# A change to a kernel

A Trainium2 kernel in raw Bass. Each change is traced through the code before it is run; then its result is given, and at the end why.

## The inputs

From the reference program:

~~~python
D_MODEL = 1024
BATCH = 1
SEQ = 1024
DEPTH = 1
GLA_HEADS = 4
GLA_DK = 64
GLA_DV = 128
GLA_QK_WIDTH = GLA_HEADS * GLA_DK
GLA_WIDTH = GLA_HEADS * GLA_DV
GATE_RANK = 16
GATE_NORMALIZER = 16.0
CHUNK = 64
CONV_WIDTH = D_MODEL // 2
CONV_GROUPS = 8
CONV_K = 3
MIX_WIDTH = GLA_WIDTH + CONV_WIDTH
D_FF = int(math.ceil(8 * D_MODEL / 3 / 256) * 256)
NORM_EPS = 1e-6
COL_Q = GLA_QK_WIDTH
COL_K = GLA_QK_WIDTH
COL_V = GLA_WIDTH
COL_G = GLA_WIDTH
COL_A = GATE_RANK
COL_CB = CONV_WIDTH
COL_CC = CONV_WIDTH
COL_CH = CONV_WIDTH
IN_COLS = COL_Q + COL_K + COL_V + COL_G + COL_A + COL_CB + COL_CC + COL_CH
CHUNK_2 = 128
A_WIDTH = D_MODEL
A_GROUPS = 8
A_GROUP_DIM = A_WIDTH // A_GROUPS
N_HEADS = 16
HEAD_DIM = 64
B_WIDTH = N_HEADS * HEAD_DIM
DILATED_PATTERNS = ((128, 1), (512, 4), (2048, 16))
BLOCK = 128
N_BRANCHES = 2
EPS = 1e-6
NEG_INF = -1e30
IN_COLS_2 = 3 * A_WIDTH + 4 * B_WIDTH + N_BRANCHES * D_MODEL
_drawn_inputs = setup_inputs
def setup_inputs(seed=0):
    out = dict(first_inputs(seed))
    for name, value in second_inputs(seed + 1).items():
        if name != "x":
            out[name + "_2"] = value
    return out
def setup_inputs(seed=0):
    import zlib
    import numpy as np
    out = dict(_drawn_inputs(seed))
    spreads = {}
    factors = {'b_gate': 8.0,
     'gla_norm_g': 6.447,
     'norm2_g': 4.673,
     'norm_f_g': 2.711,
     'b_s_2': 8.289,
     'g_v_2': 24.472}
    for name, (base, spread) in spreads.items():
        noise = np.random.default_rng([zlib.crc32(name.encode()), seed]).standard_normal(out[name].shape)
        drawn = base * np.exp(spread * noise) if base else spread * noise
        out[name] = __import__('jax').numpy.asarray(drawn.astype(out[name].dtype))
    for name, factor in factors.items():
        out[name] = (out[name] * factor).astype(out[name].dtype)
    return out
~~~

## The kernel

This version passes the check below. Parts that the changes do not touch are left out, as marked.

~~~python
import concourse.bass as bass
from concourse import mybir
from contextlib import ExitStack
import numpy as np
P = 128
D = 1024
S = 1024
KT = D // P
HALF = 512
EPS = 1e-6
GLA_HEADS, DK, DV, CHUNK, RANK = 4, 64, 128, 64, 16
NCH = S // CHUNK
# ... lines 13 to 22 left out
U_GU, TILES, DIRECT, DUOS = 33, 22, 6, 19
# ... lines 24 to 125 left out
def steps(text, before=True, done=True, head=True, first=True):
# ... lines 127 to 145 left out
def two_blocks(nc, xT, weights, vecs, gate_up, mix_w, mix_b, dist, logm, ident, out):
# ... lines 147 to 150 left out
    with ctx:
# ... lines 152 to 163 left out
        WK = place("work", [20, S])
# ... lines 165 to 211 left out
        SBG = place("att_b_gate", S, f32, wk + 17 * 4096)
        GAB = place("att_gates", [2, S], f32, wk + 18 * 4096)
        XV, XHV, XLV = (t[:].rearrange("p (j e) s -> p e j s", e=2) for t in (XR, XH, XL))
        TX = place("x_sums_split", [3, 2, 4, HALF], f32r, wk)
        WRB = place("w_raw_b", [2, KT, P], f32, wk + 12 * 4096)
        WS = place("w_sums", [4, 4, P], f32, wk + 14 * 4096)
        GATE = WK[:, 16]
        UB = place("p1_p6", HALF, f32, wk + 19 * 4096)
        XSUM = place("x_sum", [4, HALF], f32, wk + 18 * 4096)
        B7, B5, B1, B6 = 2, 3, 0, 1
        ONE, TWO = WK[:, 16], WK[:, 17]
        VTOK, AVSUM = WK[:, 18], WK[:, 18]
        MIXES = place("mix_slices", [2, 2, P], f32, wk + 19 * 4096 + 2048)
        RIGHT_IN = place("x_even_right", [4, HALF], f32, wk + 4 * 4096)
        R1 = WK[:, 19]
        WKR = place("work_split", [20, S], f32r, wk)
        RAW_UP = place("gate_up_w", 2 * P, f32, wk + 14 * 4096, rows=6 * RANK)
        A_SPLIT = place("a_split", S, f32r, wk + 13 * 4096, rows=6 * RANK)
        GSQ_RAW, GSQ_HI, GSQ_LO = WK[:, 0], WKR[:, 18], WKR[:, 0]
        MIX_H = [WKR[:, t] for t in (9, 10, 11, 12, 2, 3, 4, 7)]
        MIX_L = [WKR[:, t] for t in (0, 1, U_V, U_V + 1, 13, 14, 15, 19)]
        PBS = [PB0, PB1]
        def psum(name, shape):
            return ctx.enter_context(nc.psum_tensor(name, shape, f32))
        PD = psum("dense", [P, 2, S])
        PA = psum("aux", [P, 4, HALF])
        def dram(name, n):
            return nc.dram_tensor(name, (n, P, S), f32, kind="Internal").ap()
        d_x, d_qkv, d_mix = dram("kept_x", KT), dram("kept_qkv", 3 * KT), dram("kept_mixed", KT)
        d_x2, d_m = dram("kept_x2", KT), dram("kept_m", TILES)
        d_ya, d_yb = dram("kept_ya", KT), dram("kept_yb", KT)
        d_ga, d_gb = dram("kept_ga", KT), dram("kept_gb", KT)
        d_r1 = dram("kept_r1", 1)
        d_right = nc.dram_tensor("kept_right", (P, 4, HALF), f32, kind="Internal").ap()
        def sem(name):
            return ctx.enter_context(nc.semaphore(name))
        x_in = [sem(f"x_in{k}") for k in range(KT)]
        vec_in, tab_in, gat_in = sem("vec_in"), sem("tab_in"), [sem("gat_in0"), sem("gat_in1")]
        consts = sem("consts")
        w_raw = [sem("w_raw0"), sem("w_raw1")]
        w_first, w_lo_first = sem("w_first"), sem("w_lo_first")
        w_hi, w_lo, mm_done, evac = sem("w_hi"), sem("w_lo"), sem("mm_done"), sem("evac")
        xh, x_ready = sem("xh"), sem("x_ready")
        sq, acc, ss, rr, rt = sem("sq"), sem("acc"), sem("ss"), sem("rr"), sem("rt")
        dg, spr, rs = sem("diagonal"), sem("spread"), sem("rstd_there")
        a_there, last_half = sem("a_there"), sem("last_half")
        sp_r1, r1_in, x_sc = sem("sp_r1"), sem("r1_in"), sem("x_scaled")
        sp_right, right_in = sem("sp_right"), sem("right_in")
        cv, conv_out = sem("dve_step"), sem("conv_out")
        s_t, m_t, mh, m_ready = sem("silu_done"), sem("m_t"), sem("mh"), sem("m_ready")
        z_mm, z_abs, z_add, ga, gd = sem("z_mm"), sem("z_abs"), sem("z_add"), sem("gla_act"), sem("gla_dve")
        g_tp, g_tc, kv_mm, st_c = sem("g_tp"), sem("g_tc"), sem("kv_mm"), sem("state_c")
        g_const, sc_mm, sc_cp, sc_sel, o_mm = sem("g_const"), sem("sc_mm"), sem("sc_cp"), sem("sc_sel"), sem("o_mm")
        o_cp, o_sq, o_ss, o_rr, o_rs = sem("o_cp"), sem("o_sq"), sem("o_ss"), sem("o_rr"), sem("o_rs")
        o_rd, o_lo = sem("o_rd"), sem("o_lo")
        a_hi, a_lo, g_up = sem("a_hi"), sem("a_lo"), sem("gate_up_split")
        g_silu, g_out, q_put = sem("g_silu"), sem("g_out"), sem("q_put")
        av_t, av_g, avn, v_tp, v_tc, mix_mm, mixed = (sem(n) for n in
            ("av_t", "av_g", "avn", "v_tp", "v_tc", "mix_mm", "mixed"))
        w_sel = sem("w_sel")
        sp_x, sp_mx, sp_t = sem("sp_x"), [sem(f"sp_mx{n}") for n in range(KT // 2)], [sem("sp_t0"), sem("sp_t1")]
        au_g, mx_upd = sem("au_g"), sem("mx_upd")
        q_in, k_in, v_in, mx_in = sem("q_in"), sem("k_in"), sem("v_in"), sem("mx_in")
        q_hi, k_hi, q_lo, k_lo, bias = sem("q_hi"), sem("k_hi"), sem("q_lo"), sem("k_lo"), sem("bias")
        vt_tp, v_hi, v_lo = sem("vt_tp"), sem("v_hi"), sem("v_lo")
        s_ready, ttr, ex, rl, pn = sem("s_ready"), sem("ttr"), sem("ex"), sem("rl"), sem("pn")
        t_ready, ph, pl, pv, o_half, yh = (sem(n) for n in ("t_ready", "ph", "pl", "pv", "o_half", "yh"))
        g_act, ya_up, yb_up = sem("gate_act"), sem("ya_up"), sem("yb_up")
        gated = sem("gated")
        sp_x2, sp_m, m_in = sem("sp_x2"), [sem("sp_m0"), sem("sp_m1")], [sem("m_in0"), sem("m_in1")]
        xn, t_sum, t_hi, t_lo = (sem(n) for n in ("xn", "t_sum", "t_hi", "t_lo"))
        b_hi, b_lo = sem("b_hi"), sem("b_lo")
        d_raw = [sem("d_raw0"), sem("d_raw1")]
        w_sum, d_hi, d_lo, prod = (sem(n) for n in ("w_sum", "d_hi", "d_lo", "prod"))
        p1_kept, joined, p12 = sem("p1_kept"), sem("joined"), sem("p12")
        sp_ya = sem("sp_ya")
        ld = [sem("ld0"), sem("ld1")]
        a_in = [sem(f"y_a_in{t}") for t in range(6)]
        x_free = sem("x_free")
        m1 = sem("merged")
        fin, fin_pool, fin_act, outs = sem("fin"), sem("fin_pool"), sem("fin_act"), sem("outs")
        turns = sem("turns")
        def scaled_by(ended, t, k):
            return sum(len(e) for e in ended[:t]) + ended[t].index(k) + 1
        def store_last(eng, t, k):
            if k in ENDED_BY_ACT[t]:
                eng.wait_ge(fin_act, scaled_by(ENDED_BY_ACT, t, k))
            else:
                eng.wait_ge(fin, scaled_by(ENDED_BY_DVE, t, k))
            eng.dma_start(out[k][:, LAST[t]], XR[:, k, LAST[t]]).then_inc(outs, 16)
        def vec(c, n=1):
            return VEC[:, c:c + n]
        def one(t):
            return t.rearrange("p a n -> p (a n)")
        SQ_NORM2, SQ_F, SQ_V, SQ_END = 8, 16, 32, 40
        LD_GA, LD_GB, LD_X = 0, 16, 24
        def product(p, i, six, pair):
            return (six, 6 * p + i + 1) if i < 6 else (pair, units_before(p) + 2)
        def own(p):
            return p if p < DUOS else p - DUOS
        def units_before(p):
            return (U_DUO if p < DUOS else V_DUO) + 2 * own(p)
        def half(p, i):
            return (7 * own(p) + i + 2 + (min(p // 4, 3) if p < DUOS else min(own(p) // 8, 1))) % 4
        def held(p, i):
            same = [r for r in range(7 * (p - own(p)), 7 * p + i) if half(r // 7, r % 7) == half(p, i)]
            return (same[-1] // 7, same[-1] % 7) if same else None
        def w_pair(p):
            return WRB if own(p) % 2 else WR
        def raw_in(p):
            q = own(p)
            turns_before = 0 if p < DUOS else (DUOS + 1 - q % 2) // 2
            return d_raw[q % 2], 32 * (turns_before + q // 2 + 1)
        def quarter(p, i):
            if i in (0, 1, 3, 6):
                return WS[:, (0, 1, 3, 6).index(i)]
            row, col = {2: (0, 0), 4: (0, 1), 5: (1, 1)}[i]
            return w_pair(p)[:, row].rearrange("p (j e) c -> p e j c", e=2)[:, col]
        def kept(t):
            if 8 <= t < 16:
# ... lines 332 to 337 stand in the diff
            return slice(CHUNK * (c % 2), CHUNK * (c % 2 + 1))
        def rows_s(c):
            return rows_v(c + 1)
        def bank(b):
            return PD[:, b // 2, b % 2 * HALF:(b % 2 + 1) * HALF]
        block = ctx.enter_context(nc.Block())
        def all_stages(engine, stage):
            first, final = Pair(0), Pair(PAIRS - 1)
            stage(first, 0, head=False)
            stage(first, 1, before=(first, 0))
            with engine.Fori(0, PAIRS - 1) as j:
                now, following = Pair(0, j), Pair(1, j)
                stage(now, 2, before=(now, 1), done=(now, 0))
                stage(now, 3, before=(now, 2), done=(now, 1))
                stage(following, 0, before=(now, 3), done=(now, 2))
                stage(following, 1, before=(following, 0), done=(now, 3))
            stage(final, 2, before=(final, 1), done=(final, 0))
            stage(final, 3, before=(final, 2), done=(final, 1), head=False)
        @block.sync
        def _(sp):
            def load(u):
                if u.c >= 2:
                    sp.wait_ge(w_lo, u.count(-1))
                sp.dma_start(WR[:, u.slot].rearrange("p k c -> p (k c)"),
                             weights[where(u.c) if u.reg is None else u.count()]).then_inc(w_raw[u.slot], 16)
            def loads(c, n):
                if n >= 2:
                    with sp.Fori(0, n // 2) as i:
                        load(Unit(c, i, 2))
                        load(Unit(c + 1, i, 2))
                if n % 2:
                    load(Unit(c + n - 1))
            for k in range(KT):
                sp.dma_start(XR[:, k], xT[k]).then_inc(x_in[k], 16)
                if k == 0:
                    load(Unit(0))
                if k == 3:
                    load(Unit(1))
            loads(2, 2)
            sp.dma_start(IDN[:], ident).then_inc(tab_in, 16)
            for r in range(6):
                sp.dma_start(RAW_UP[r * RANK:(r + 1) * RANK], gate_up).then_inc(tab_in, 16)
            loads(4, 20)
            sp.wait_ge(o_mm, GLA_HEADS)
            for k in range(KT):
                if k == 6:
                    loads(24, 2)
                if k >= 6:
                    sp.wait_ge(x_ready, 8 + k - 6 + 1)
                sp.dma_start(XR[:, k], xT[k]).then_inc(x_in[k], 16)
            loads(26, U_DUO - 26)
            def load_duo(p):
                if own(p) == 0:
                    sp.wait_ge(w_lo, units_before(p))
                elif p == 1:
                    sp.wait_ge(mm_done, U_OUT + KT)
                elif own(p) == 1:
                    sp.wait_ge(m_ready, TILES)
                else:
                    sp.wait_ge(w_sum, 4 * (p - 2) + 4)
                    sp.wait_ge(d_lo, 6 * (p - 2) + 6)
                for s in range(2):
# ... lines 400 to 409 stand in the diff
                    sp.wait_ge(b_lo, again(3))
                    sp.wait_ge(sp_x2, 16 * KT)
                    for k in range(KT):
                        sp.dma_start(XR[:, k], d_x2[k]).then_inc(x_in[k], 16)
            sp.wait_ge(w_sum, 4 * (DUOS - 2) + 4)
            sp.wait_ge(d_lo, 6 * (DUOS - 2) + 6)
            for t in range(4):
                load_m(t)
            sp.wait_ge(w_sum, 4 * DUOS)
            sp.wait_ge(d_lo, 6 * DUOS)
            for s in range(2):
# ... lines 421 to 427 stand in the diff
                load(Unit(U_DOWN + 2 + m))
            for m in range(8):
                if m < 6:
                    load_m(16 + m)
                load(Unit(U_DOWN + 10 + m))
            for m in range(6):
                load(Unit(U_DOWN + 18 + m))
            for d in range(V_DIRECT):
                load(Unit(U_W + d))
            def load_mix(g):
                if g >= 2:
                    sp.wait_ge(mixed, g - 1)
                for r, src in enumerate((mix_w, mix_b)):
                    sp.dma_start(MIXES[:, g % 2, r], src[:, g * P:(g + 1) * P]).then_inc(gat_in[g % 2], 16)
            for q in range(V_DUOS):
                load_duo(DUOS + q)
                if q == 3:
                    load_mix(0)
                    load_mix(1)
                elif 8 <= q < 14:
                    load_mix(q - 6)
            def load_qk(j, h, first):
                if not first:
                    sp.wait_ge(q_lo, 2 * j + h)
                    sp.wait_ge(k_lo, 2 * j + h)
                for t, sm, c in ((Q2, q_in, 0), (K2, k_in, 1)):
                    src = d_qkv[3 * j + c, h * DH:(h + 1) * DH, :]
                    sp.dma_start(t[0:DH], src).then_inc(sm, 16)
                    sp.dma_start(t[DH:P], src).then_inc(sm, 16)
            def load_v(j, first):
                if not first:
                    sp.wait_ge(vt_tp, 2 * j)
                sp.dma_start(VT[:], d_qkv[3 * j + 2]).then_inc(v_in, 16)
            def load_mixed(j):
                sp.wait_ge(sp_ya, 16 * j + 16)
                sp.dma_start(MXL[:], d_mix[j + 1]).then_inc(mx_in, 16)
            for t in range(2):
                sp.wait_ge(sp_t[t], 16 * 12)
            sp.wait_ge(sp_mx[0], 32)
            load_qk(0, 0, True)
            sp.wait_ge(sp_mx[1], 32)
            load_v(0, True)
            p = DUOS + V_DUOS - 1
            sp.wait_ge(prod, 6 * p + 1)
            sp.dma_start(DIST[:], dist).then_inc(tab_in, 16)
            sp.dma_start(LOGM[:], logm).then_inc(tab_in, 16)
            sp.wait_ge(w_sum, 4 * p + 4)
            sp.wait_ge(d_lo, 6 * p + 6)
            for m in range(2):
                u = Unit(U_ATT + m)
                sp.dma_start(WR[:, u.slot].rearrange("p k c -> p (k c)"), weights[where(u.c)]
                             ).then_inc(w_raw[u.slot], 16)
                if m == 0:
                    sp.wait_ge(prod, 6 * p + 2)
                    sp.wait_ge(sp_right, 16)
                    sp.dma_start(RIGHT_IN[:], d_right
                                 ).then_inc(right_in, 16)
            sp.wait_ge(prod, 6 * p + 4)
            sp.dma_start(MXL[:], d_mix[0]).then_inc(mx_in, 16)
            for n in (2, 3):
                sp.wait_ge(sp_mx[n], 32)
            with sp.Fori(0, PAIRS - 1) as j:
                load_qk(j, 1, False)
                load(Unit(U_ATT + 2, j, 4))
                load(Unit(U_ATT + 3, j, 4))
                load_v(j + 1, False)
                load_mixed(j)
# ... lines 495 to 521 left out
            for k in range(KT):
# ... lines 523 to 525 left out
                fetch(d_yb[k], m_ready, 22 + k + 1)
# ... lines 527 to 543 left out
        def _(pool):
            def split(u):
                pool.wait_ge(w_hi, u.count(1))
                for at4 in (slice(0, 4), slice(4, 8)):
                    last = pool.tensor_tensor(WL[:, u.slot, at4], WR[:, u.slot, at4],
                                              WH[:, u.slot, at4].bitcast(f32), ALU.subtract)
# ... lines 550 to 558 left out
            for n, ks in enumerate(FIRST_W):
                pool.wait_ge(w_first, n + 1)
                pool.tensor_tensor(WL[:, 0, ks], WR[:, 0, ks], WH[:, 0, ks].bitcast(f32), ALU.subtract
# ... lines 562 to 580 left out
            def lo_half(p, i):
# ... lines 582 to 584 left out
                pool.tensor_tensor(WL[:, h // 2, at4], quarter(p, i), WH[:, h // 2, at4].bitcast(f32),
                                   ALU.subtract).then_inc(*((d_lo, 1) if i < 6 else (w_lo, 2)))
# ... lines 587 to 624 left out
        def _(pe):
            def unit(u, H=XH, L=XL, nk=KT, ready=None, between=None, half=None, banks=None, freed=None):
# ... lines 627 to 635 left out
                for g, (t, k) in enumerate(order):
# ... lines 637 to 643 left out
                    hi, lo = (H[k][:, tok], L[k][:, tok]) if isinstance(H, list) else (H[:, k, tok], L[:, k, tok])
                    pe.matmul(dst, WH[:, u.slot, k], hi, start=(k == 0), stop=False)
                    pe.matmul(dst, WH[:, u.slot, k], lo, start=False, stop=False)
                    last = pe.matmul(dst, WL[:, u.slot, k], hi, start=False, stop=(k == nk - 1))
# ... lines 648 to 669 left out
            def spread(n, hi, lo, bank=0):
                pe.wait_ge(dg, n)
                for t in range(2):
                    tok = slice(t * HALF, (t + 1) * HALF)
                    pe.matmul(PA[:, bank + t], ONES[:].bitcast(f32r), hi[:, tok], start=True, stop=False)
                    last = pe.matmul(PA[:, bank + t], ONES[:].bitcast(f32r), lo[:, tok], start=False, stop=True)
# ... lines 676 to 799 left out
            def times(p, i, hi, lo, b, first):
# ... lines 801 to 803 left out
                for j in range(4):
                    wh, wl = WH[:, h // 2, 4 * (h % 2) + j], WL[:, h // 2, 4 * (h % 2) + j]
                    pe.matmul(bank(b), wh, hi[:, j], start=(first and j == 0), stop=False, skip_group_check=True)
                    pe.matmul(bank(b), wh, lo[:, j], start=False, stop=False, skip_group_check=True)
                    last = pe.matmul(bank(b), wl, hi[:, j], start=False, stop=(j == 3), skip_group_check=True)
# ... lines 809 to 853 left out
            for n, tiles in enumerate(DOWN_TILES):
                of = [kept(8 * n + k) for k in range(tiles)]
                his, los = [h for h, _ in of], [x for _, x in of]
                unit(Unit(U_DOWN + 8 * n), H=his, L=los, nk=tiles, ready=(m_ready, 8 * n),
# ... lines 858 to 933 left out
            def weigh_v(pair, m, k):
# ... lines 935 to 938 left out
                lo = max(0, k - 4 * sb) * P
                dst = PA[:, 3, lo:HALF]
                pe.matmul(dst, VHL[:, m // 2, k], PH[:, k % 2, lo:HALF], start=(k == 0), stop=False)
                pe.matmul(dst, VHL[:, m // 2, k], PL[:, k % 2, lo:HALF], start=False,
# ... lines 943 to 966 left out
            unit(Unit(U_PB), H=MH, L=ML, ready=(m_ready, 22))
# ... lines 968 to 1022 left out
        def _(act):
            def split(u):
# ... lines 1025 to 1029 left out
                act.copy(WH[:, u.slot], WR[:, u.slot]).then_inc(w_hi, 1)
# ... lines 1031 to 1044 left out
            def rstd(n, dst=R[:], bank=0):
                act.wait_ge(spr, n)
                act.copy(dst, one(PA[:, bank:bank + 2])).then_inc(rs, 1)
# ... lines 1048 to 1050 left out
            for k in range(KT):
                act.wait_ge(x_in[k], 16)
                act.activation(XH[:, k], XR[:, k], ACT.Copy, scale=vec(V_G1 + k)).then_inc(xh, 1)
                if k == 0:
                    act.wait_ge(w_raw[0], 16)
                    for ks in FIRST_W:
                        act.copy(WH[:, 0, ks], WR[:, 0, ks]).then_inc(w_first, 1)
                if k == 5:
# ... lines 1059 to 1061 left out
                    act.copy(WH[:, 1, :, 0:RANK], WR[:, 1, :, 0:RANK]).then_inc(w_hi, 1)
# ... lines 1063 to 1067 left out
            for u in range(1, U_OUT):
                split(Unit(u + 2))
                if u == 2:
                    rstd(1)
                    act.wait_ge(a_there, 1)
                    for r in (0, 4 * RANK):
                        act.copy(A_SPLIT[r:r + 2 * RANK], WK[0:2 * RANK, 0]).then_inc(a_hi, 1)
# ... lines 1075 to 1095 left out
                for n in AT_TURN.get(u, ()):
# ... lines 1097 to 1100 left out
                    if i < 2:
                        act.copy(KTOK[:, blocks, i * P:(i + 1) * P], src).then_inc(g_tc, 1)
                    else:
                        of = VS[i - 2][:].rearrange("p (b e) d -> p e b d", e=2)
                        act.copy(of[rows_v(0), 0, blocks], src[rows_v(0)])
                        act.copy(of[rows_v(1), 1, blocks], src[rows_v(1)]).then_inc(g_tc, 1)
# ... lines 1107 to 1110 left out
                if u in AT_SCORES:
                    for h in (2 * AT_SCORES.index(u), 2 * AT_SCORES.index(u) + 1):
# ... lines 1113 to 1116 left out
                        for e in range(2):
                            last = act.copy(SC[rows_s(e), h % 2, :, rows_v(e)], q[:, e])
                        last.then_inc(q_put, 1)
                if u in AT_O:
                    h = AT_O.index(u)
                    act.wait_ge(o_mm, h + 1)
                    act.copy(MIXED[h], one(PA[:, 2:4])).then_inc(o_cp, 1)
                    act.wait_ge(o_cp, h + 1)
                    if h:
                        act.wait_ge(o_ss, h)
                    act.activation(GSQ_RAW, MIXED[h], ACT.Square).then_inc(o_sq, 1)
                    act.wait_ge(o_sq, 2 * h + 1)
                    act.copy(GSQ_HI, GSQ_RAW).then_inc(o_sq, 1)
                if u - 1 in AT_NORM:
                    h = AT_NORM.index(u - 1)
                    act.wait_ge(o_rr, h + 1)
                    act.activation(GT, GT, ACT.Sqrt).then_inc(o_rs, 1)
                for k in AT_SPLIT.get(u, ()):
                    if k < 4:
                        act.wait_ge(g_out, k + 1)
                    else:
                        act.wait_ge(conv_out, k - 3)
                    act.copy(MIX_H[k], MIXED[k]).then_inc(xh, 1)
            def hi_part(k, src, scale=None):
                if scale is None:
                    act.copy(XH[:, k], src).then_inc(xh, 1)
                else:
                    act.activation(XH[:, k], src, ACT.Copy, scale=scale).then_inc(xh, 1)
            for k in range(KT):
                split(Unit(U_OUT + k + 2))
                act.wait_ge(evac, U_OUT + k + 1)
                act.dma_start(d_x2[k], XR[:, k]).then_inc(sp_x2, 16)
                hi_part(k, XR[:, k], vec(V_G2 + k))
                square(XR[:, k], SQ_NORM2 + k)
            root(2)
            rstd(2)
            act.preload_act_table(ACT.Silu)
            act.wait_ge(gd, GD_ALL + 1)
            def silu_gate(t):
                act.wait_ge(evac, U_GU + 2 * t + 1)
                act.activation(GATE, GATE, ACT.Silu).then_inc(s_t, 1)
            def store_m(t):
                act.wait_ge(m_t, t + 1)
                act.dma_start(d_m[t], m_buffer(t)).then_inc(sp_m[t % 2], 16)
            def hi_sum(n, src, sums=0):
                act.wait_ge(t_sum, sums + n + 1)
                act.copy(TX[:, n, 0], src).then_inc(t_hi, 1)
            def hi_again(e, t, p=0):
                act.wait_ge(mm_done, units_before(p))
                act.wait_ge(t_sum, 4 if p < DUOS else 8)
                tok = slice(t * HALF, (t + 1) * HALF)
                for js in AGAIN_PARTS[0 if (e, t) == (0, 0) else 1]:
                    act.copy(XHV[:, e, js, tok], XV[:, e, js, tok]).then_inc(b_hi, 1)
            def hi_half(p, i):
                if held(p, i) is None:
                    act.wait_ge(mm_done, units_before(p) - 1 + i // 2)
                else:
                    act.wait_ge(*product(*held(p, i), prod, mm_done))
                if i in (0, 1, 3, 6):
                    act.wait_ge(w_sum, 4 * p + (0, 1, 3, 6).index(i) + 1)
                else:
                    act.wait_ge(*raw_in(p))
                h = half(p, i)
                act.copy(WH[:, h // 2, 4 * (h % 2):4 * (h % 2) + 4], quarter(p, i)
                         ).then_inc(*((d_hi, 1) if i < 6 else (w_hi, 2)))
            def keep_p1(p):
                act.wait_ge(prod, 6 * p + 3)
                act.wait_ge(evac, units_before(p))
                act.copy(UB[:], bank(B1)).then_inc(p1_kept, 1)
            def silu_left(p):
                act.wait_ge(prod, 6 * p + 5)
                act.wait_ge(m_t, T_DUO + p)
                act.activation(GATE[:, 0:HALF], bank(B1), ACT.Silu).then_inc(p12, 1)
            def silu_right(p):
                act.wait_ge(evac, U_DUO + 2 * p + 2)
                act.activation(GATE[:, HALF:S], GATE[:, HALF:S], ACT.Silu).then_inc(s_t, 1)
            def m_hi(t):
                act.wait_ge(m_in[t % 2], 16 * (t // 2 + 1))
                if t < 6:
                    act.wait_ge(prod, 6 * (DUOS - 1) + (1, 2, 4)[t // 2])
                elif t == 6:
# ... lines 1198 to 1209 stand in the diff
            store_m(0)
            hi_sum(0, XSUM[:])
            hi_sum(1, XV[:, 0, :, HALF:S])
            split(Unit(U_GU + 4))
            silu_gate(1)
            hi_sum(2, XSUM[:])
            split(Unit(U_GU + 5))
            store_m(1)
            hi_half(0, 0)
            hi_half(0, 1)
            silu_gate(2)
            hi_half(0, 2)
            hi_again(0, 0)
            hi_half(0, 3)
            hi_again(1, 0)
            for p in range(DUOS - 1):
                hi_half(p, 4)
                if p == 0:
                    hi_again(0, 1)
                    hi_again(1, 1)
                store_m(T_DUO + p - 1)
                hi_half(p, 5)
                keep_p1(p)
                hi_half(p, 6)
                hi_half(p + 1, 0)
                silu_left(p)
                hi_half(p + 1, 1)
                hi_half(p + 1, 2)
                hi_half(p + 1, 3)
                silu_right(p)
            p = DUOS - 1
            hi_half(p, 4)
            m_hi(0)
            m_hi(1)
            hi_half(p, 5)
            store_m(T_DUO + p - 1)
            keep_p1(p)
            hi_half(p, 6)
            m_hi(2)
            m_hi(3)
            silu_left(p)
            u = Unit(U_DOWN)
            act.wait_ge(w_raw[u.slot], u.turn(16, 1))
            act.wait_ge(prod, 6 * p + 5)
            act.copy(WH[:, u.slot], WR[:, u.slot]).then_inc(w_hi, 1)
            m_hi(4)
            m_hi(5)
            silu_right(p)
            store_m(T_DUO + p)
            split(Unit(U_DOWN + 1))
            m_hi(6)
            m_hi(7)
            for m in range(8):
                split(Unit(U_DOWN + 2 + m))
                m_hi(8 + m)
            for m in range(8):
                split(Unit(U_DOWN + 10 + m))
                if m < 6:
                    m_hi(16 + m)
            for k in range(8):
                split(Unit(U_DOWN + 18 + k))
                act.wait_ge(evac, U_DOWN + 16 + k + 1)
                act.dma_start(d_x[k], XR[:, k]).then_inc(sp_x, 16)
                hi_part(k, XR[:, k], GG[:, k:k + 1])
                square(XR[:, k], SQ_F + 2 * k)
                square(XR[:, k], SQ_F + 2 * k + 1, vec(V_GF + k))
            act.wait_ge(rr, 4)
# ... lines 1277 to 1288 left out
            def head_k(pair, h):
                act.wait_ge(k_in, pair.count(64, 32 * h + 32))
                act.copy(KH[:], K2[:]).then_inc(k_hi, 1)
            def left_half(q):
                p = DUOS + q
                act.wait_ge(prod, 6 * p + 5)
                if is_qkv(q):
# ... lines 1296 to 1298 left out
                    act.copy(ONE[:, 0:HALF], bank(B1)).then_inc(p12, 1)
# ... lines 1300 to 1335 left out
            def tokens_first(g):
                if g:
                    act.wait_ge(mix_mm, g)
                for h in range(2):
                    act.wait_ge(v_tp, 2 * g + h + 1)
                    act.copy(VTOK[:, h * HALF:(h + 1) * HALF], PA[:, h]).then_inc(v_tc, 1)
# ... lines 1342 to 1364 left out
            for q in range(V_DUOS):
# ... lines 1366 to 1399 left out
                else:
# ... lines 1401 to 1403 left out
                    act.copy(WH[:, u.slot], WR[:, u.slot]).then_inc(w_hi, 1)
                    act.wait_ge(right_in, 16)
                    act.wait_ge(prod, 6 * p + 6)
                    act.copy(XHV[:, 0, :, HALF:S], RIGHT_IN[:]).then_inc(b_hi, 1)
# ... lines 1408 to 1417 left out
            def p_hi(pair, m, k):
                base, sb = steps_before(m), m % 2
                lo = max(0, k - 4 * sb) * P
# ... lines 1421 to 1424 left out
                act.copy(PH[:, k % 2, lo:HALF], PA[:, bank, lo:HALF]).then_inc(ph, 1)
            def o_part(pair, m):
                act.wait_ge(pv, pair.count(24, steps_before(m) + 4 + 4 * (m % 2)))
                act.copy(OT[0:DH], PA[DH:P, 3]).then_inc(o_half, 1)
# ... lines 1429 to 1452 left out
            def stage(pair, m, before=None, done=None, head=True):
                if m == 1 and not done:
                    act.wait_ge(sp_mx[3], 32)
                for kind, n in steps(ACT_STEPS[m % 2], bool(before), bool(done), head, m < 2):
# ... lines 1457 to 1476 left out
                    elif kind == "v" and m == 1:
# ... lines 1478 to 1480 left out
                        act.copy(VHL[:, :, 4 * n:4 * n + 4, 0:DH].rearrange("p h b d -> p b h d"),
# ... lines 1482 to 1506 left out
            for k in range(KT):
# ... lines 1508 to 1515 left out
                act.activation(MH[:, k], WK[:, TMP + n % 2], ACT.Copy, scale=0.5).then_inc(mh, 1)
# ... lines 1517 to 1535 left out
            def copy_piece(t):
                act.wait_ge(spr, 7 + 2 * t)
                act.copy(R[:, LAST[t]], PA[:, 2, 0:len(LAST_BLOCKS[t]) * P]).then_inc(rs, 1)
# ... lines 1539 to 1561 left out
        def _(dve):
            def lo_part(k, src, n, scale=None, H=XH, L=XL, made=xh, ready=x_ready):
                dve.wait_ge(made, n)
                if scale is None:
                    dve.tensor_tensor(L[:, k], src, H[:, k].bitcast(f32), ALU.subtract).then_inc(ready, 1)
                else:
                    dve.scalar_tensor_tensor(L[:, k], src, scale, H[:, k].bitcast(f32),
                                             ALU.mult, ALU.subtract).then_inc(ready, 1)
# ... lines 1570 to 1582 left out
            def diagonals_split(n, hi, lo):
# ... lines 1584 to 1587 left out
                chain(dve.tensor_tensor(RTL[:], RT[:, n % 4], RTH[:].bitcast(f32), ALU.subtract))
                for dst, of in ((hi, RTH[:].bitcast(f32)), (lo, RTL[:])):
# ... lines 1590 to 1609 left out
            for k in range(KT):
                lo_part(k, XR[:, k], k + 1, vec(V_G1 + k))
                if k == 6:
                    dve.wait_ge(w_hi, 2)
                    dve.wait_ge(w_lo, 1)
                    dve.tensor_tensor(WH[:, 1, :, RANK:2 * RANK], WR[:, 1, :, 0:RANK],
                                      WH[:, 1, :, 0:RANK].bitcast(f32), ALU.subtract).then_inc(w_lo, 1)
# ... lines 1617 to 1629 left out
            dve.tensor_tensor(WGU[low], RAW_UP[low], WGU[low].bitcast(f32), ALU.subtract).then_inc(g_up, 1)
# ... lines 1631 to 1636 left out
            dve.tensor_tensor(A_SPLIT[2 * RANK:4 * RANK], WK[0:2 * RANK, 0], A_SPLIT[0:2 * RANK].bitcast(f32),
                              ALU.subtract).then_inc(a_lo, 1)
            def gla_gates(stage):
                for j in range(2):
# ... lines 1641 to 1644 left out
                    if stage == 1:
# ... lines 1646 to 1652 left out
                        dve.tensor_tensor(e3, b3[:, :, CHUNK - 1:CHUNK].to_broadcast([P, NCH, CHUNK]), b3,
                                          ALU.subtract).then_inc(gd, 1)
# ... lines 1655 to 1659 left out
            def gla_decays():
# ... lines 1661 to 1664 left out
                for j in range(2):
                    dve.wait_ge(ga, 3 + j)
                    dve.wait_ge(z_add, j + 1)
                    dve.scalar_tensor_tensor(ZZ[j], ZZ[j], 0.0, ZE[j], ALU.min, ALU.subtract).then_inc(gd, 1)
# ... lines 1669 to 1708 left out
            for u in range(U_OUT):
# ... lines 1710 to 1736 left out
                    gla_decays()
                if u in (AT_Z + 1, AT_Z + 2):
                    gla_gates(u - AT_Z)
                if u in AT_KV:
                    gla_states(AT_KV.index(u))
                if u in AT_SCORES:
                    for p in range(2):
                        gla_scores(2 * AT_SCORES.index(u) + p)
                if u in AT_O:
                    h = AT_O.index(u)
                    dve.wait_ge(o_sq, 2 * h + 2)
                    dve.tensor_tensor(GSQ_LO, GSQ_RAW, GSQ_HI.bitcast(f32), ALU.subtract).then_inc(o_lo, 1)
                if u in AT_NORM:
                    gla_norm(AT_NORM.index(u))
                if u - 1 in AT_NORM:
                    gla_gate(AT_NORM.index(u - 1))
                for k in AT_SPLIT.get(u, ()):
                    dve.wait_ge(xh, 8 + k + 1)
                    dve.tensor_tensor(MIX_L[k], MIXED[k], MIX_H[k].bitcast(f32), ALU.subtract
                                      ).then_inc(x_ready, 1)
            def add_to_residual(u, k):
                dve.wait_ge(mm_done, u.count(1))
                dve.tensor_tensor(XR[:, k], PD[:, u.slot], XR[:, k], ALU.add).then_inc(evac, 1)
            for k in range(KT):
                dve.wait_ge(x_in[k], 32)
                add_to_residual(Unit(U_OUT + k), k)
                lo_part(k, XR[:, k], 16 + k + 1, vec(V_G2 + k))
                add_square(SQ_NORM2 + k, k == 0, WK[:, TMP + 2])
            mean_recip(2)
            diagonals_split(2, WKR[:, TMP + 3], WKR[:, TMP + 2])
            dve.wait_ge(rs, 2)
            dve.tensor_tensor(GG[:], vec(V_GF, KT), vec(V_H2, KT), ALU.mult).then_inc(gd, 1)
            dve.wait_ge(gd, GD_ALL + 1)
            def gated_tile(t):
                dve.wait_ge(evac, U_GU + 2 * t + 2)
                dve.wait_ge(s_t, t + 1)
                dve.tensor_tensor(m_buffer(t), GATE, m_buffer(t), ALU.mult).then_inc(m_t, 1)
            def lo_sum(n, src, sums=0):
                dve.wait_ge(t_hi, sums + n + 1)
                dve.tensor_tensor(TX[:, n, 1], src, TX[:, n, 0].bitcast(f32), ALU.subtract).then_inc(t_lo, 1)
            def lo_again(n, e, t):
                tok = slice(t * HALF, (t + 1) * HALF)
                parts = AGAIN_PARTS[0 if n % 4 == 0 else 1]
                for i, js in enumerate(parts):
                    dve.wait_ge(b_hi, again(n) - len(parts) + i + 1)
                    dve.tensor_tensor(XLV[:, e, js, tok], XV[:, e, js, tok], XHV[:, e, js, tok].bitcast(f32),
                                      ALU.subtract).then_inc(b_lo, 1)
            def weight_sums(p, part=None):
                dve.wait_ge(*raw_in(p))
                (a11, a12), (a21, a22) = ([w_pair(p)[:, r].rearrange("p (j e) c -> p e j c", e=2)[:, e]
                                           for e in range(2)] for r in range(2))
                if part == 0 or part is None:
                    if part == 0:
                        dve.wait_ge(d_lo, 6 * (p - 1) + 2)
                    elif own(p):
                        dve.wait_ge(d_lo, 6 * (p - 1) + 4)
                    dve.tensor_tensor(WS[:, 0], a11, a21, ALU.subtract).then_inc(w_sum, 1)
                    dve.tensor_tensor(WS[:, 1], a21, a22, ALU.add).then_inc(w_sum, 1)
                    if part == 0:
                        return
                if part == 1:
                    dve.wait_ge(d_lo, 6 * (p - 1) + 4)
                dve.wait_ge(w_sum, 4 * p + 2)
                dve.tensor_tensor(WS[:, 2], WS[:, 1], a11, ALU.subtract).then_inc(w_sum, 1)
                dve.wait_ge(w_sum, 4 * p + 3)
                if own(p):
                    dve.wait_ge(w_lo, units_before(p))
                dve.tensor_tensor(WS[:, 3], a12, WS[:, 2], ALU.subtract).then_inc(w_sum, 1)
# ... lines 1805 to 1811 stand in the diff
                dve.scalar_tensor_tensor(XR[:, k], XR[:, k], vec(V_G2 + k), R[:], ALU.mult, ALU.mult
                                         ).then_inc(xn, 1)
            scaled(Unit(U_GU + 1), m_buffer(0))
            gated_tile(0)
            left, right = slice(0, HALF), slice(HALF, S)
            b11, b12, b21, b22 = (XV[:, e, :, tok] for e in range(2) for tok in (left, right))
            dve.wait_ge(xn, KT)
            dve.tensor_tensor(XSUM[:], b22, b12, ALU.subtract).then_inc(t_sum, 1)
            dve.wait_ge(t_sum, 1)
            dve.tensor_tensor(b12, b12, b11, ALU.subtract).then_inc(t_sum, 1)
            lo_sum(0, XSUM[:])
            scaled(Unit(U_GU + 2), GATE)
            dve.wait_ge(t_lo, 1)
            dve.wait_ge(t_sum, 2)
            dve.tensor_tensor(XSUM[:], b22, b12, ALU.subtract).then_inc(t_sum, 1)
            lo_sum(1, b12)
            dve.wait_ge(sp_m[0], 16)
            scaled(Unit(U_GU + 3), m_buffer(1))
            gated_tile(1)
            dve.wait_ge(t_lo, 2)
            dve.wait_ge(t_sum, 3)
            dve.tensor_tensor(b12, b21, XSUM[:], ALU.subtract).then_inc(t_sum, 1)
            lo_sum(2, XSUM[:])
            dve.wait_ge(m_t, 2)
            scaled(Unit(U_GU + 4), GATE)
            weight_sums(0)
            weight_sums(1, 0)
            dve.wait_ge(sp_m[1], 16)
            scaled(Unit(U_GU + 5), m_buffer(2))
            lo_again(0, 0, 0)
            gated_tile(2)
            lo_again(1, 1, 0)
            lo_again(2, 0, 1)
            for p in range(DUOS):
                t = T_DUO + p
                up = m_buffer(t)
                if p == DUOS - 1:
                    m_lo(0)
                    m_lo(1)
                dve.wait_ge(prod, 6 * p + 4)
                dve.wait_ge(p1_kept, p + 1)
                dve.tensor_tensor(UB[:], UB[:], bank(B6), ALU.add).then_inc(joined, 1)
                if p:
                    dve.wait_ge(sp_m[t % 2], 16 * (t // 2))
                dve.wait_ge(joined, 4 * p + 1)
                dve.tensor_tensor(up[:, right], UB[:], bank(B7), ALU.add).then_inc(joined, 1)
                dve.wait_ge(joined, 4 * p + 2)
                dve.tensor_tensor(up[:, right], up[:, right], bank(B5), ALU.add).then_inc(joined, 1)
                if p == 0:
                    lo_again(3, 1, 1)
                if p == DUOS - 1:
                    m_lo(2)
                    m_lo(3)
                elif p:
                    weight_sums(p + 1)
                dve.wait_ge(prod, 6 * p + 6)
                dve.tensor_tensor(up[:, left], UB[:], bank(B7), ALU.add).then_inc(joined, 1)
                if p == 0:
                    weight_sums(1, 1)
                dve.wait_ge(mm_done, U_DUO + 2 * p + 2)
                dve.tensor_tensor(GATE[:, right], UB[:], bank(B5), ALU.add).then_inc(evac, 2)
                if p == DUOS - 1:
                    m_lo(4)
                    m_lo(5)
                dve.wait_ge(joined, 4 * p + 4)
                dve.wait_ge(p12, p + 1)
                dve.wait_ge(s_t, t + 1)
                dve.tensor_tensor(up, GATE, up, ALU.mult).then_inc(m_t, 1)
# ... lines 1880 to 1914 left out
            def head_q(pair, h):
                dve.wait_ge(q_hi, pair.count(2, h + 1))
                dve.scalar_tensor_tensor(QS[DH:P], Q2[DH:P], DH ** -0.5, QS[DH:P].bitcast(f32),
                                         ALU.mult, ALU.subtract).then_inc(q_lo, 1)
            def head_k(pair, h):
                dve.wait_ge(k_hi, pair.count(2, h + 1))
                dve.tensor_tensor(KL[:], K2[:], KH[:].bitcast(f32), ALU.subtract).then_inc(k_lo, 1)
# ... lines 1922 to 1940 left out
            dve.tensor_tensor(XSUM[:], b22, b12, ALU.subtract).then_inc(t_sum, 1)
            dve.wait_ge(t_sum, 5)
            dve.wait_ge(sp_right, 16)
            dve.tensor_tensor(b12, b12, b11, ALU.subtract).then_inc(t_sum, 1)
# ... lines 1945 to 1948 left out
            dve.tensor_tensor(XSUM[:], b22, b12, ALU.subtract).then_inc(t_sum, 1)
# ... lines 1950 to 1953 left out
            dve.tensor_tensor(b12, b21, XSUM[:], ALU.subtract).then_inc(t_sum, 1)
# ... lines 1955 to 1962 left out
            for q in range(V_DUOS):
# ... lines 1964 to 2005 left out
                if q == V_DUOS - 1:
                    dve.wait_ge(b_hi, again(7) + 1)
                    dve.tensor_tensor(XLV[:, 0, :, right], RIGHT_IN[:], XHV[:, 0, :, right].bitcast(f32),
                                      ALU.subtract).then_inc(b_lo, 1)
# ... lines 2010 to 2041 left out
            def p_lo(pair, m, k):
                base, sb = steps_before(m), m % 2
                lo = max(0, k - 4 * sb) * P
                bank = k % 2 if sb else 1
                dve.wait_ge(ph, pair.count(24, base + k + 1))
                dve.tensor_tensor(PL[:, k % 2, lo:HALF], PA[:, bank, lo:HALF],
                                  PH[:, k % 2, lo:HALF].bitcast(f32), ALU.subtract).then_inc(pl, 1)
# ... lines 2049 to 2063 left out
            def stage(pair, m, before=None, done=None, head=True):
                if m == 1 and not done:
                    dve.wait_ge(sp_mx[3], 32)
                for kind, n in steps(DVE_STEPS[m % 2], bool(before), bool(done), head, m < 2):
# ... lines 2068 to 2090 left out
                    elif kind == "v" and m == 1:
                        dve.wait_ge(v_hi, pair.count(2, n + 1))
                        blk = VHL[:, :, 4 * n:4 * n + 4].rearrange("p h b d -> p b h d")
                        dve.tensor_tensor(blk[:, :, :, DH:P],
                                          PA[:, n].rearrange("p (b h d) -> p b h d", h=2, d=DH),
                                          blk[:, :, :, 0:DH].bitcast(f32), ALU.subtract).then_inc(v_lo, 1)
# ... lines 2097 to 2112 left out
            for k in range(KT):
# ... lines 2114 to 2119 left out
                lo_part(k, WK[:, TMP + n % 2], 22 + k + 1, 0.5, H=MH, L=ML, made=mh, ready=m_ready)
# ... lines 2121 to 2247 left out
~~~

## The check

Each version is built for the chip and then run in the instruction-level simulator with its race detector on. The run must end, and the outputs must be finite and agree with the reference within bounds. A version can fail by a data race, a semaphore race, a deadlock, NaN or inf, wrong values, a read of memory that it has not written, or a refusal by the build. The simulator fills memory that was never written with NaN and refuses most reads of bytes that still belong to an earlier tile.

## Change 1, to the kernel above

~~~diff
--- before.py
+++ after.py
@@ -332,6 +332,8 @@
                 return XH[:, t - 8], XL[:, t - 8]
             a = {6: 14, 7: 16}.get(t, 2 * (t % 16))
             return WKR[:, a], WKR[:, a + 1]
+        def staged(t):
+            return WK[:, 17 if t == 7 else 12 + t % 2]
         def m_buffer(t):
             return WK[:, 17 if t < 2 else 17 + t % 2]
         def rows_v(c):
@@ -400,10 +402,12 @@
                     sp.dma_start(w_pair(p)[:, s].rearrange("p k c -> p (k c)"), weights[where(units_before(p) + s)]
                                  ).then_inc(raw_in(p)[0], 16)
             def load_m(t):
-                if t >= 2:
+                if t == 7:
+                    sp.wait_ge(sp_m[0], 16 * (TILES // 2))
+                elif t >= 2:
                     sp.wait_ge(m_ready, t - 1)
                 sp.wait_ge(sp_m[t % 2], 16 * (t // 2 + 1))
-                sp.dma_start(WK[:, 12 + t % 2], d_m[t]).then_inc(m_in[t % 2], 16)
+                sp.dma_start(staged(t), d_m[t]).then_inc(m_in[t % 2], 16)
             for p in range(DUOS):
                 load_duo(p)
                 if p == 3:
@@ -421,7 +425,7 @@
                 u = Unit(U_DOWN + s)
                 sp.dma_start(WR[:, u.slot].rearrange("p k c -> p (k c)"), weights[where(u.c)]
                              ).then_inc(w_raw[u.slot], 16)
-            for t in range(4, 8):
+            for t in (4, 5, 7, 6):
                 load_m(t)
             for m in range(8):
                 load_m(8 + m)
@@ -1198,12 +1202,11 @@
                     act.wait_ge(w_lo, U_DOWN)
                 elif t == 7:
                     act.wait_ge(m_t, TILES)
-                    act.wait_ge(sp_m[0], 16 * (TILES // 2))
                 elif t < 16:
                     act.wait_ge(mm_done, U_DOWN)
                 else:
                     act.wait_ge(mm_done, U_DOWN + 8)
-                act.copy(kept(t)[0], WK[:, 12 + t % 2]).then_inc(mh, 1)
+                act.copy(kept(t)[0], staged(t)).then_inc(mh, 1)
             split(Unit(U_GU + 2))
             silu_gate(0)
             split(Unit(U_GU + 3))
@@ -1805,7 +1808,7 @@
             def m_lo(t):
                 dve.wait_ge(mh, t + 1)
                 hi, lo = kept(t)
-                dve.tensor_tensor(lo, WK[:, 12 + t % 2], hi.bitcast(f32), ALU.subtract).then_inc(m_ready, 1)
+                dve.tensor_tensor(lo, staged(t), hi.bitcast(f32), ALU.subtract).then_inc(m_ready, 1)
             scaled(Unit(U_GU), GATE)
             dve.wait_ge(sp_x2, 16 * KT)
             for k in range(KT):
~~~

### Trace

1. The diff, hunk by hunk.
 - Hunk 1 adds `staged(t)`: WK column 17 for t = 7, else column 12 + t % 2.
 - Hunk 2, `load_m`: for t = 7 the wait `m_ready >= 6` becomes `sp_m[0] >= 16 * (TILES // 2)`, and the destination becomes `staged(t)`. The semaphore is still `m_in[t % 2]`.
 - Hunk 3: SP issues loads 4, 5, 7, 6 in place of 4, 5, 6, 7.
 - Hunk 4, `m_hi` on ACT: for t = 7 the wait on `sp_m[0]` is removed, and the source becomes `staged(t)`.
 - Hunk 5, `m_lo` on DVE: the source becomes `staged(t)`.

2. Column 17, earlier users. `m_buffer(t)` is `WK[:, 17 if t < 2 else 17 + t % 2]`, so the last even tile, 20, sits in column 17 and tile 21 in column 18. TILES is 22, so the even tiles 0, 2, ..., 20 are eleven stores, each adding 16 to `sp_m[0]`, for a total of 176. The new wait is 16 * 11 = 176, met only when all even stores have landed. Tile 20's product was written before its store, because `store_m` waits `m_t >= t + 1`. So load 7 overwrites column 17 only after its last printed use. `TWO`, the other printed name for this column, belongs to the later products.

3. Column 17, later users. `kept(7)` has a = 16, so hi is column 16 and lo is column 17. `m_lo(7)` then subtracts in place: `lo` and `staged(7)` are the same 1024 fp32 words with the same pattern. Each element is read and replaced at its own address, so there is no shifted overlap. The operation is a two-input `tensor_tensor` in SBUF with both inputs on the same partitions, which is legal. ACT reads column 17 in `m_hi(7)` before DVE overwrites it, and `dve.wait_ge(mh, t + 1)` with value 8 orders the two.

4. The removed ACT wait: does anything else guard column 17? It protected the store of tile 20 from `m_lo(7)`. Now SP waits for 176 before load 7, ACT waits for load 7 through `m_in[1] >= 64`, and DVE waits on `mh`. Column 16, the hi destination, is GATE; `act.wait_ge(m_t, TILES)` remains and covers the last multiply that reads it.

5. Deadlock of the new order? With p = DUOS - 1 = 18 and T_DUO = TILES - DUOS = 3 (its definition is left out; the tile counts give 3), `store_m(T_DUO + p - 1)` stores tile 20. ACT issues it after `hi_half(p, 5)`, before `m_hi(2)`. It needs `m_t >= 21`, which DVE reaches at the end of p = 17. Load 7 depends on nothing later than this. Load 6 follows and needs `m_ready >= 5`, that is `m_lo(4)`, which needs only load 4 and earlier. No cycle appears.

6. The staging columns 12 and 13. Load 6 goes to column 12 after `m_lo(4)`, as before. Load 8 waits `m_ready >= 7`, so `m_lo(6)` has finished with column 12. Load 9 waits `m_ready >= 8`, while column 13 was last read by `m_lo(5)`. These reuses are guarded.

7. The semaphore `m_in[1]`. Odd loads 1, 3, 5, 7 each add 16, and `m_hi(t)` waits `m_in[t % 2] >= 16 * (t // 2 + 1)`: 16, 32, 48, 64. In the old code load 3 waits `m_ready >= 2`, load 5 waits `m_ready >= 4`, and load 7 waited `m_ready >= 6`. Each means the previous odd tile had passed `m_hi` and `m_lo`, so only one load at a time was in flight on `m_in[1]`.

8. Does the new wait for load 7 still imply that load 5 was consumed? `sp_m[0] >= 176` speaks only of stores of even tiles. ACT issues tile 20's store before `m_hi(2)`, far ahead of `m_hi(5)`. SP issues load 5 after `m_ready >= 4`, that is after `m_lo(3)`, which follows `m_hi(3)`, itself after that store's issue. So the store may already have landed when load 5 is issued. The other wait in `load_m(7)`, `sp_m[1] >= 64`, concerns the stores of tiles 1, 3, 5 and 7, long done. SP can therefore issue load 7 directly behind load 5, with nothing between them.

9. Numbers. Before load 5, `m_in[1]` is 32. Loads 5 and 7 in flight together bring up to 32 more. `m_hi(5)` waits for 48. Suppose twelve engines finish their shares of both loads while four have finished neither: the count is 32 + 24 = 56, and the wait passes although part of column 13 is old tile 3 data. The Trainium skill on DMA engines says exactly this: two DMAs in flight sharing one semaphore can let the earlier wait pass before the earlier transfer has landed, and placing both on one queue does not give order across the 16 engines.

10. Could something hold load 7 until `m_hi(5)` has passed? ACT's order is `silu_left`, the U_DOWN copy, `m_hi(4)`, `m_hi(5)`. Nothing SP waits for before load 7 is signalled by or after `m_hi(5)`. Even if tile 20's store is slow, its landing is unrelated to load 5. The wait for 48 is thus open to increments of either load.

11. The even side: load 6 waits `m_ready >= 5`, after `m_hi(4)` consumed load 4, so `m_in[0]` stays serial. For the wait of 64 by `m_hi(7)`, load 9 waits `m_ready >= 8`, so no third load is in flight. Only the wait for 48 is exposed.

12. Weighing. The memory side of the change is consistent: column 17 is free, the in-place subtraction is sound and no cycle forms. The fault is the shared `m_in[1]`: dropping `m_ready >= 6` for load 7 also dropped the serialisation of loads 5 and 7. The same early pass would let ACT read column 13 during load 5's write, but the root is the wait at 48 that different increments can meet. The forecast is a semaphore race on `m_in[1]`.

Verdict before the run: it fails with a semaphore race (chance of passing: 9 in 100).

### Result

The version failed with a semaphore race.

~~~text
SemaphoreRace: Activation (I-12013) waits for semaphore $219 m_in1 >= 48, which can be met by SP (I-321) (incremented it to 48) and also by SP (I-324) (incremented it to 64): on hardware the wait may pass after either.
~~~

## Trying a fix

Steps 8 to 10 found it: the wait `m_in1 >= 48` is `m_hi(5)`, SP I-321 is load 5 and I-324 is load 7. `load_m(7)` must wait until `m_hi(5)` has passed; `mh >= 6` proves that without waiting for `m_lo(5)`, and column 17 stays.

~~~diff
--- before.py
+++ after.py
@@ -405,4 +405,5 @@
                 if t == 7:
                     sp.wait_ge(sp_m[0], 16 * (TILES // 2))
+                    sp.wait_ge(mh, 6)
                 elif t >= 2:
                     sp.wait_ge(m_ready, t - 1)
~~~

The sixth increment of `mh` comes from the copy in `m_hi(5)`, behind its wait for 48, so load 7's increments are ordered after that wait. The new risk is a cycle: load 6 now stands behind this wait too. `m_hi(5)` needs only loads up to 5 and weights already requested, and the old `m_ready >= 6` already implied `mh >= 6`. A hidden fault over column 17 is the remaining, smaller risk. Chance of passing: 91 in 100.

The patched version passed the check.

The run confirms that `sp.wait_ge(mh, 6)` removes the race and forms no cycle; the patched version was not run on a chip. It cures the fault but gives up the overlap of loads 5 and 7, and load 6, issued behind load 7, waits too. Another place is `m_in` itself: a separate semaphore for load 7. "`load_m(7)` must wait until `m_hi(5)` has passed" is too strict: a wait by SP for `m_in[1] >= 48` before load 7 would order its increments after all of load 5's, which is enough, so `mh >= 6` orders more than the race needs. "`m_hi(5)` needs only loads up to 5 and weights already requested" leaves out its wait for `prod`, which depends on no later load.

## Why change 1 failed

The deciding rule comes from the Trainium skill's page on DMA: two DMAs in flight should not share a semaphore when a wait takes only the earlier one's count, because the later one's engine completions can fill the earlier one's count. An increment that the wait did not count is safe once it is ordered after that wait, or after the increments that the wait counted. A chip can be harmed: ACT may copy column 13 before load 5 has wholly landed (not run). In the original kernel `m_ready >= 6` kept load 7 behind `m_lo(5)`.

The trace in hindsight. The forecast was right, and for the right cause. Step 8 decided it, by finding no wait between load 5 and load 7; step 9 supplied the count, 32 + 24 = 56. Two side claims are false. Step 2 calls `TWO` "the other printed name" for column 17, but `SBG` is also placed at `wk + 17 * 4096`. Step 5 says "Load 7 depends on nothing later than this", but SP reaches it only after load 5, whose `m_ready >= 4` needs `m_lo(3)` and so `m_hi(3)`, later than tile 20's store; step 8 has this right. Neither changes the outcome. `T_DUO` = 3 in step 5 rested on a left-out definition. The pass of the patched version settles, in the simulator, the doubts over column 17, the in-place subtraction and deadlock.

To carry over. When a DMA's wait is replaced to let it start earlier, check whether the old wait also kept it from being in flight with another DMA on the same semaphore; if so, either order it after the earlier DMA's full count has arrived or after the wait that counts it, or give it its own semaphore and recount the later thresholds.
